# A change to a kernel

A Trainium2 kernel in Tile for eight cores. Each change is traced through the code before it is run; then its result is given, and at the end why.

## The inputs

From the reference program:

~~~python
D_MODEL = 2048
BATCH = 1
SEQ = 256
DEPTH = 2
PLE_DIM = 256
MIX_WIDTH = D_MODEL
DN_WIDTH = MIX_WIDTH // 2
HG_WIDTH = MIX_WIDTH - DN_WIDTH
DN_HEAD_DIM = 128
DN_HEADS = DN_WIDTH // DN_HEAD_DIM
HG_HEAD_DIM = 128
HG_HEADS = HG_WIDTH // HG_HEAD_DIM
CONV_WIDTH = 4
DN_CHUNK = 64
HG_CHUNK = 64
NORM_EPS = 1e-6
L2_EPS = 1e-6
SPLITS = (3 * DN_WIDTH, DN_WIDTH, DN_HEADS, DN_HEADS, HG_WIDTH, HG_WIDTH, HG_WIDTH, HG_WIDTH)
IN_WIDTH = sum(SPLITS)
kernel_name = "hybrid_gdn_hgrn2_parallel_heads"
_drawn_inputs = setup_float32
def setup_float32(seed: int = 0) -> dict:
    key = jax.random.key(0)
    ks = jax.random.split(key, 16)
    f32 = jnp.float32
    x = jax.random.normal(ks[0], (BATCH, SEQ, D_MODEL), f32)
    p = jax.random.normal(ks[1], (DEPTH, BATCH, SEQ, PLE_DIM), f32)
    norm_w = 1.0 + 0.02 * jax.random.normal(ks[2], (DEPTH, D_MODEL), f32)
    w_in = jax.random.normal(ks[3], (DEPTH, D_MODEL, IN_WIDTH), f32) * D_MODEL ** -0.5
    dn_conv_w = jax.random.normal(ks[4], (DEPTH, CONV_WIDTH, 3 * DN_WIDTH), f32) * CONV_WIDTH ** -0.5
    dn_A_log = jnp.log(jax.random.uniform(ks[5], (DEPTH, DN_HEADS), f32, 1.0, 16.0))
    dt = jnp.exp(jax.random.uniform(ks[6], (DEPTH, DN_HEADS), f32, np.log(1e-3), np.log(1e-1)))
    dn_dt_bias = dt + jnp.log(-jnp.expm1(-dt))
    dn_norm_w = 1.0 + 0.02 * jax.random.normal(ks[7], (DEPTH, DN_HEAD_DIM), f32)
    hg_lb_logits = 0.5 * jax.random.normal(ks[8], (DEPTH, HG_WIDTH), f32)
    hg_norm_w = 1.0 + 0.02 * jax.random.normal(ks[9], (DEPTH, HG_HEAD_DIM), f32)
    w_out = jax.random.normal(ks[10], (DEPTH, MIX_WIDTH, D_MODEL), f32) * MIX_WIDTH ** -0.5
    w_ple_up = jax.random.normal(ks[11], (DEPTH, PLE_DIM, D_MODEL), f32) * PLE_DIM ** -0.5
    w_ple_gate = jax.random.normal(ks[12], (DEPTH, D_MODEL, D_MODEL), f32) * D_MODEL ** -0.5
    final_norm_w = 1.0 + 0.02 * jax.random.normal(ks[13], (D_MODEL,), f32)
    return {"x": x, "p": p, "norm_w": norm_w, "w_in": w_in, "dn_conv_w": dn_conv_w,
            "dn_A_log": dn_A_log, "dn_dt_bias": dn_dt_bias, "dn_norm_w": dn_norm_w,
            "hg_lb_logits": hg_lb_logits, "hg_norm_w": hg_norm_w, "w_out": w_out,
            "w_ple_up": w_ple_up, "w_ple_gate": w_ple_gate, "final_norm_w": final_norm_w}
def setup_float32(seed=0):
    import zlib
    import numpy as np
    out = dict(_drawn_inputs(seed))
    spreads = {}
    factors = {'norm_w': 2.826,
     'dn_norm_w': 6.296,
     'hg_lb_logits': 3.452,
     'hg_norm_w': 6.043,
     'final_norm_w': 2.774}
    for name, (base, spread) in spreads.items():
        noise = np.random.default_rng([zlib.crc32(name.encode()), seed]).standard_normal(out[name].shape)
        drawn = base * np.exp(spread * noise) if base else spread * noise
        out[name] = __import__('jax').numpy.asarray(drawn.astype(out[name].dtype))
    for name, factor in factors.items():
        out[name] = (out[name] * factor).astype(out[name].dtype)
    return out
def setup_inputs():
    return {k: jnp.asarray(v).astype(jnp.bfloat16) for k, v in setup_float32(0).items()}
~~~

## The kernel

This version passes the check below. Parts that the changes do not touch are left out, as marked.

~~~python
from concourse import mybir
import concourse.bass as bass
import contextlib
F32 = mybir.dt.float32
BF = mybir.dt.bfloat16
I32 = mybir.dt.int32
ALU = mybir.AluOpType
ACT = mybir.ActivationFunctionType
ALL = ("core_a", "core_b", "hbm")
GROUPS = [list(range(8))]
EPS = 1e-6
SYNC = mybir.DependencyInfo(mybir.DependencyClass.Sync, mybir.DependencyReason.DATA)
def input_shard_spec():
# ... lines 14 to 20 left out
        "final_norm_w": (ALL,),
# ... lines 22 to 27 stand in the diff
class Thread:
    def __init__(self, gen, prio, t):
        self.gen, self.prio, self.t, self.req = gen, prio, t, None
class Sched:
# ... lines 32 to 35 left out
    def add(self, gen, prio=5, t=0.0):
        th = Thread(gen, prio, t)
        self.threads.append(th)
        self.step(th, None)
# ... lines 40 to 58 left out
    def run(self):
        while self.threads:
# ... lines 61 to 99 left out
            e0 = first.req[0]
            s, _, th = min((c for c in cand if c[2].req[0] == e0 and c[0] <= s0 + 0.2), key=lambda c: (c[1], c[0]))
            tok = None
            if len(th.req) > 2 and th.req[2] is not None:
# ... lines 104 to 110 stand in the diff
    ins = {k_: v_[tuple(slice(None) for _ in v_.shape)] for k_, v_ in ins.items()}
# ... lines 112 to 118 stand in the diff
def build(tc, nc, ins, out, es):
    V, S, G, T = nc.vector, nc.scalar, nc.gpsimd, nc.tensor
    cst = es.enter_context(tc.sbuf_pool(name="cst", bufs=1))
    wp = es.enter_context(tc.sbuf_pool(name="wp", bufs=1))
# ... lines 123 to 133 stand in the diff
    xs = sb.tile([128, 2, 2048], BF, name="xs", tag="b8a")
    x_ap = ins["x"][0].rearrange("(t p) d -> p t d", p=128)
    for t in range(2):
        nc.scalar.dma_start(out=xs[:, t, :], in_=x_ap[:, t, :])
# ... lines 138 to 146 left out
    def load_block(l, nm, half=None):
        ks = HALF[half]
        if nm in ("hf", "hi"):
# ... lines 150 to 157 left out
    def load_wide(which, l):
        src = ins["w_out" if which == "wo" else "w_ple_gate"]
# ... lines 160 to 163 left out
    def load_p(l):
        a = nc.sync.dma_start(out=pin[:, l, :, :], in_=ins["p"][l, 0].rearrange("(t p) d -> p t d", p=128))
        wu[l] = wp.tile([128, 2, 256], BF, name=f"wu{l}")
        b = nc.sync.dma_start(out=wu[l][:], in_=ins["w_ple_up"][l].rearrange("(k p) n -> p k n", p=128))
        return [a, b]
    def after(dmas, what):
        for d in dmas:
            tc.add_manual_dep(d.ins, what.ins.name, SYNC, reason="bulk load behind exchange")
# ... lines 172 to 185 left out
    for nm in ("q", "hf", "hi", "hq", "v", "hz", "z"):
        load_block(0, nm)
# ... lines 188 to 193 stand in the diff
        out=wba[1][:], in_=ins["w_in"][1, bass.ds(pid * 256, 256), 4096:4112].rearrange("(c p) n -> p c n", p=128)
    )
    fnw = sb.tile([128, 256], BF, name="fnw")
    ARR0 = {"k": 8.6, "ba": 9.7, "q": 13.5, "fi": 19.3, "hq": 22.2, "v": 25.1, "hz": 28.0, "z": 30.9}
# ... lines 198 to 201 left out
    one_c, eps_c, eps128_c = cc_[:, 0:1], cc_[:, 1:2], cc_[:, 2:3]
    ones_bf = cst.tile([128, 128], BF, name="ones_bf")
# ... lines 204 to 211 stand in the diff
    G.iota(si[:], pattern=[[0, 128]], base=0, channel_multiplier=1)
    idf = cst.tile([128, 128], F32, name="idf")
    V.tensor_tensor(idf[:], ri[:], si[:], op=ALU.is_equal)
    lm = cst.tile([128, 8, 128], BF, name="lm")
    V.tensor_copy(lm[:, 7, :], idf[:])
    idb = lm[:, 7, :]
# ... lines 218 to 226 left out
    for nm in ("k", "q", "v"):
        xpads[nm] = wk.tile([128, 260], BF, name=f"xpad{nm}")
        V.memset(xpads[nm][:, 0:3], 0.0)
    ss0 = sb.tile([128, 2], F32, name="ss0")
    sqj = sb.tile([128, 2048], BF, name="sqj", tag="Am")
# ... lines 232 to 253 stand in the diff
        yield ("at", 2.2)
        tok = yield ("P", 0.1, "i")
        nps = pi.tile([128, 16], BF, name="nps", tag="i")
        T.transpose(nps[:], vec[0:16, :], lm[0:16, 7, 0:16])
# ... lines 258 to 291 stand in the diff
        else:
            yield ("V", 0.6)
            V.tensor_tensor(
                hT0[:, 4 * q : 4 * q + 4, t * 128 : (t + 1) * 128], tp[:],
                nw0[:, 4 * q : 4 * q + 4].unsqueeze(2).to_broadcast([128, 4, 128]), op=ALU.mult,
# ... lines 297 to 301 left out
    def t_vc():
        yield ("at", 8.8)
        tok = yield ("P", 0.1, "c")
        vps = pc.tile([128, 48], BF, name="vps", tag="c")
        T.transpose(vps[:], vec[:], lm[0:48, 7, 0:48])
        yield ("V", 0.12)
# ... lines 308 to 328 stand in the diff
        yield ("V", 0.14)
        V.tensor_tensor(caus[:], ge[:, 0, :], idb, op=ALU.add)
        yield ("f", ev_lm)
    def t_cm():
# ... lines 333 to 347 stand in the diff
        yield ("f", ev_cm)
    def t_sc():
        m16 = cst.tile([128, 128], I32, name="m16")
# ... lines 351 to 385 left out
        tok = yield ("P", 0.3, "c")
# ... lines 387 to 391 left out
    def t_res():
        yield ("at", 33.0)
        for c in range(2):
            tok = yield ("P", 0.2, "c")
            tp = pc.tile([128, 256], BF, name="tpx", tag="c")
# ... lines 397 to 403 left out
    def layer(l):
        w = W[l]
        E = {}
        def ev(n):
# ... lines 408 to 415 stand in the diff
            evx = X["evx"]
            hk = [evx[:, k % 2, k // 2, :] for k in range(16)]
            rbc = sb.tile([128, 256], F32, name="rbc1")
            rcol = sb.tile([128, 2], F32, name="rcol1")
# ... lines 420 to 428 left out
        A = ctxA.__enter__()
        trig = {}
        def send(cc, slot, dst, src, key, delay=2.9, repeat="R p f -> S p R f"):
            inc = cc.remote_dma_broadcast_einops(dst, src, remote_sem=cc.sems[slot], repeat=repeat)
            trig[key] = cc.last_trigger
            cc.wait_inc(cc.sems[slot], inc, acquire=[dst])
        def t_proj():
            blocks = ["k", "ba", "q", "fi", "hq", "v", "hz", "z"]
            first = []
            for nm in blocks:
                if nm == "ba" and l == 1:
                    continue
                if l == 0:
                    yield ("at", ARR0[nm])
                else:
                    yield ("w", X["arr"][nm])
# ... lines 445 to 455 stand in the diff
                        g, e = kgroups[1]
                        yield ("w", e)
# ... lines 458 to 474 stand in the diff
                            )
# ... lines 476 to 496 stand in the diff
                return t_conv(nm, ps, tok)
# ... lines 498 to 500 left out
        def sigm(src, nm, tok=None, out=None):
            e = wk.tile([128, 256], F32, name=f"e_{nm}")
            yield ("A", 0.3)
# ... lines 504 to 511 stand in the diff
            S.activation(out, e[:], ACT.Exp, scale=-1.0)
# ... lines 513 to 517 left out
        At = wk.tile([128, 384], BF, name="At")
        Pt = wk.tile([128, 384], BF, name="Pt")
        vt = wk.tile([128, 2, 128], BF, name="vt")
        Xf = [None, None]
# ... lines 522 to 529 stand in the diff
            cp = pc.tile([128, 256], F32, name="cp", tag="c")
# ... lines 531 to 534 left out
            sg = wk.tile([128, 256], BF, name=f"s_{nm}")
# ... lines 536 to 569 left out
            xn = kn if nm == "k" else qn
# ... lines 571 to 573 left out
            if nm == "q":
# ... lines 575 to 579 left out
                yield ("w", ev("Dc"))
# ... lines 581 to 590 stand in the diff
                nr = 16
# ... lines 592 to 600 stand in the diff
                yield ("A", 0.31)
                S.activation(rbc[:], rbc[:], ACT.Exp, scale=-0.5)
# ... lines 603 to 618 stand in the diff
                yield ("V", 0.2)
                V.scalar_tensor_tensor(
                    jk2[:], rbc[:, t * 128 : (t + 1) * 128], 1.0, idf[:], op0=ALU.mult, op1=ALU.mult,
# ... lines 622 to 631 stand in the diff
            S.activation(ab[:], bas[:, 1, :], ACT.Abs, bias=dt_c)
            yield ("A", 0.31)
            S.activation(ab[:], ab[:], ACT.Exp, scale=-1.0)
            yield ("A", 0.4)
            S.activation(ab[:], ab[:], ACT.Ln, bias=one_c)
# ... lines 637 to 642 stand in the diff
            yield ("V", 0.6)
            V.tensor_tensor_scan(Sc[:], cc_[:, 0:1].to_broadcast([128, 256]), ab[:], 0.0, op0=ALU.mult, op1=ALU.add)
            scol = wk.tile([128, 2], F32, name="scol")
            for t in range(2):
                jk = wk.tile([128, 128], F32, name="jk")
                yield ("V", 0.2)
                V.scalar_tensor_tensor(
                    jk[:], Sc[:, t * 128 : (t + 1) * 128], 1.0, idf[:], op0=ALU.mult, op1=ALU.mult,
                    accum_out=scol[:, t : t + 1],
                )
            De = wk.tile([128, 384], F32, name="De")
            yield ("V", 0.26)
            V.tensor_scalar(De[:, 0:256], Sc[:], scol[:, 0:1], 0.0, op0=ALU.subtract, op1=ALU.max)
            yield ("V", 0.2)
            V.tensor_scalar(De[:, 256:384], Sc[:, 128:256], scol[:, 1:2], 0.0, op0=ALU.subtract, op1=ALU.max)
            yield ("A", 0.5)
            S.activation(Dc[:], De[:], ACT.Exp, scale=nexpA[:, l : l + 1])
            yield ("w", ev_lm)
            yield ("V", 0.14)
            V.tensor_tensor(Dc[:, 0:128], Dc[:, 0:128], caus[:], op=ALU.mult)
            yield ("V", 0.14)
            V.tensor_tensor(Dc[:, 256:384], Dc[:, 256:384], caus[:], op=ALU.mult)
            yield ("f", ev("Dc"))
        def t_at():
# ... lines 667 to 676 left out
            V.tensor_tensor(At[:], kkp[:], Dc[:], op=ALU.mult)
# ... lines 678 to 689 stand in the diff
            T.matmul(tps[:], BT[:, 0, :], idb, start=True, stop=True)
            XY = w2.tile([128, 2, 128], BF, name=f"XY{t}")
            yield ("V", 0.2)
            V.tensor_tensor(XY[:, 0, :], idb, tps[:], op=ALU.subtract)
            yield ("f", tok)
# ... lines 695 to 700 stand in the diff
                Tm = wk.tile([128, 128], BF, name=f"Tm{t}")
                yield ("A", 0.16)
                S.activation(Tm[:], tps[:], ACT.Copy)
# ... lines 704 to 720 left out
        ef = wk.tile([128, 2, 128], F32, name="ef")
        hv = wk.tile([128, 2, 128], BF, name="hv")
        nrc = wk.tile([128, 2], F32, name="nrc")
        hkk = wk.tile([128, 2, 128], BF, name="hkk")
        hq = wk.tile([128, 2, 128], BF, name="hq")
        EK = sb.tile([128, 2, 2, 8, 128], BF, name="EK", tag="b8a")
        EE, Kx = EK[:, 0], EK[:, 1]
        Qx = sb.tile([128, 2, 8, 128], BF, name="Qx", tag="Qx")
# ... lines 729 to 747 stand in the diff
            yield ("f", ev("nrc"))
        def t_hf():
            yield ("V", 0.2)
            V.tensor_scalar(ef[:], ef[:], 1e18, None, op0=ALU.min)
            l1 = wk.tile([128, 2, 128], F32, name="l1")
# ... lines 753 to 760 left out
            if l == 1:
                yield ("V", 0.34)
                V.tensor_tensor(ef[:], ef[:], lbb[:].unsqueeze(1).to_broadcast([128, 2, 128]), op=ALU.mult)
                l2 = wk.tile([128, 2, 128], F32, name="l2", tag="sgf")
# ... lines 765 to 775 stand in the diff
                    yield ("go", t_ep(t, half), 2)
            tok = yield ("P", 0.13, "c")
            ktp = pc.tile([128, 2, 128], BF, name="ktp", tag="c")
# ... lines 779 to 783 left out
            else:
                S.activation(hkk[:], ktp[:], ACT.Copy, scale=lbp[:, 0:1])
            yield ("f", tok, ev("hkk"))
# ... lines 787 to 796 stand in the diff
            left[f"E{t}"] -= 1
            if left[f"E{t}"] == 0:
                yield ("f", ev(f"E{t}"))
# ... lines 800 to 802 left out
                V.tensor_tensor(
                    Kx[:, t], EE[:, t], hkk[:, t, :].unsqueeze(1).to_broadcast([128, 8, 128]), op=ALU.mult
# ... lines 805 to 819 stand in the diff
            yield ("V", 0.6)
            V.tensor_tensor(
                Qx[:, t], EE[:, t], hq[:, t, :].unsqueeze(1).to_broadcast([128, 8, 128]), op=ALU.mult
# ... lines 823 to 849 left out
        def t_oh():
# ... lines 851 to 856 left out
            for i in range(8):
                T.matmul(oh[:, 128:256], hv[:, 1, :], Am[:, 1, i, :], start=i == 0, stop=False)
            T.matmul(oh[:, 128:256], hv[:, 0, :], Ax[:], start=False, stop=True)
            yield from t_tail(oh, tok, "h", pg, "g")
# ... lines 861 to 876 stand in the diff
            yield ("A", 0.31)
            S.activation(sq[:], o[:], ACT.Square)
# ... lines 879 to 896 left out
            if which == "h":
                send(A, 0, evyb[:], y[:], "yb")
                yield ("fd", ev("yb"), 2.6)
                if l == 0:
                    after([load_block(1, "k", 0), load_block(1, "k", 1)], trig["yb"])
# ... lines 902 to 909 stand in the diff
# ... lines 910 to 935 left out
# ... lines 936 to 943 stand in the diff
                for t in range(2):
                    T.transpose(tp[:, t * 128 : (t + 1) * 128], pin[:, l, t, kk * 128 : (kk + 1) * 128], idb)
# ... lines 946 to 948 left out
            for c in range(2):
                cs = slice(c * 128, (c + 1) * 128)
                tok = yield ("P", 0.25, "c")
                ups_ = pc.tile([128, 256], F32, name="upp", tag="c")
                for kk in range(2):
                    if l == 0:
                        T.matmul(ups_[:], wu[l][:, kk, cs], pT[:, l, kk, :], start=kk == 0, stop=kk == 1)
# ... lines 956 to 976 stand in the diff
                cs = slice(c * 128, (c + 1) * 128)
# ... lines 978 to 984 stand in the diff
            hb = wk.tile([128, 256], BF, name=f"hb{c}")
            if l == 0:
                yield ("w", ev_h0)
# ... lines 988 to 997 left out
            V.tensor_tensor(h1[:, c, :], ps[:], h[:, c, :], op=ALU.add)
            yield ("f", tok, ev(f"hh{c}"))
        B = {}
# ... lines 1001 to 1007 stand in the diff
                B["z"] = [sb.tile([128, 8, 258], BF, name=f"evz{t}") for t in range(2)]
# ... lines 1009 to 1025 stand in the diff
                        T.matmul(ps[:], evh[0][:, R, cs], wg[l][:, 2 * R, :], start=R == 0, stop=False)
            yield ("w", ev("h1"))
            for c in range(2):
                cs = slice(c * 128, (c + 1) * 128)
# ... lines 1030 to 1036 stand in the diff
                        T.matmul(ps[:], evh[1][:, R, cs], wg[l][:, 2 * R + 1, :], start=False, stop=R == 7)
                yield ("go", (t_x if l == 0 else t_fin)(c, ps, tok), 0)
# ... lines 1039 to 1044 left out
            hws = [wk.tile([128, 256], BF, name=f"hw{c}") for c in range(2)]
# ... lines 1046 to 1051 stand in the diff
            S.activation(upw[:, c, :], uph[:, c, :], ACT.Copy, scale=nw_c)
# ... lines 1053 to 1059 stand in the diff
            V.tensor_tensor(m_[:], th[:], upw[:, c, :], op=ALU.mult)
            yield ("V", 0.34)
            V.tensor_tensor(hws[c][:], m_[:], huw[:, c, :], op=ALU.add)
# ... lines 1063 to 1071 left out
        def t_b():
            yield ("w", ev("sq0"), ev("sq1"))
            tok = yield ("P", 0.5, "c")
            bss = pc.tile([16, 512], F32, name="bss", tag="c")
            for c in range(2):
# ... lines 1077 to 1083 stand in the diff
            send(B["cc"], 2, X["evb"][:], bsl[:], "b", repeat="R p f -> S (R p) f")
# ... lines 1085 to 1094 left out
        if l == 1:
            hu = sb.tile([128, 2, 256], F32, name="hut")
            of = sb.tile([128, 2, 8, 256], BF, name="of", tag="b8b")
        def t_hu():
            yield ("w", ev("hh0"), ev("hh1"))
            for t in range(2):
                tok = yield ("P", 0.3, "c")
# ... lines 1102 to 1114 stand in the diff
            V.tensor_tensor(m_[:], th[:], uph[:, t, :], op=ALU.mult)
            yield ("V", 0.34)
            V.tensor_tensor(m_[:], m_[:], hu[:, t, :], op=ALU.add)
# ... lines 1118 to 1143 left out
        def t_fin_a(t, evz, sst):
# ... lines 1145 to 1148 left out
                out=out[0, t * 128 : (t + 1) * 128, :], in_=of[:, t].rearrange("p r n -> p (r n)")
# ... lines 1150 to 1156 stand in the diff
            sch.add(t_vc(), 1)
            sch.add(t_sc(), 4)
            sch.add(t_lm(), 4)
            sch.add(t_cm(), 6)
            sch.add(t_res(), 8)
        t0 = 0.0
# ... lines 1163 to 1171 left out
        for t in range(2):
            for half in range(2):
                sch.add(t_am(t, half), 2, t0)
        sch.add(t_ax(), 2, t0)
# ... lines 1176 to 1181 stand in the diff
                sch.add(t_pre(c), 3, t0)
            sch.add(t_b(), 1, t0)
# ... lines 1184 to 1191 left out
~~~

## The check

Each version is built for the chip and then run in the instruction-level simulator with its race detector on. The run must end, and the outputs must be finite and agree with the reference within bounds. A version can fail by a data race, a semaphore race, a deadlock, NaN or inf, wrong values, a read of memory that it has not written, or a refusal by the build. The simulator fills memory that was never written with NaN and refuses most reads of bytes that still belong to an earlier tile. Tile gives a tile its slot at its first write; tiles of one tag take their slots in the order in which the code first writes them, while other ready work may be reordered; a deadlock over slots is found when the kernel is built. The race detector takes semaphore waits and drains, with what follows from them, as order. Queue order serves between TensorE's matmuls and transposes, except in the row-tile case below; on another engine it does not order a compute instruction's write after an earlier compute instruction's read, whatever the distance. It also counts as data races, when nothing orders them, two engines on one PSUM bank and 32-partition quadrant, reads included; two matmuls from different row tiles of one tiling mode into one bank and quadrant; and two Pool instructions in which different Q7 cores both read or both write the same 16 partitions, the cores being counted from each operand's start partition. A wait on an engine's compute instruction covers its earlier compute instructions. Most reads of SBUF or PSUM bytes last written under another tensor's name are refused, padding included.

## Change 1, to the kernel above

~~~diff
--- before.py
+++ after.py
@@ -22,6 +22,7 @@
     }
 OFF = {"q": 0, "k": 1024, "v": 2048, "z": 3072, "hq": 4112, "hf": 5136, "hi": 6160, "hz": 7184}
 LAT = 0.15
+ET = mybir.EngineType
 class Ev:
     def __init__(self, t=None):
         self.t = t
@@ -104,7 +105,7 @@
                 tok = Ev()
                 self.rings[th.req[2]][1].append(tok)
             self.clk[e0] = s + th.req[1]
-            th.t = s + th.req[1] + LAT
+            th.t = s + th.req[1] + (th.req[3] if len(th.req) > 3 else LAT)
             self.step(th, tok)
 def kernel(tc, ins, outs):
     nc = tc.nc
@@ -112,7 +113,7 @@
     with contextlib.ExitStack() as es:
         es.enter_context(
             tc.manual_schedule(
-                engines={mybir.EngineType.PE, mybir.EngineType.Activation, mybir.EngineType.DVE}
+                engines={ET.PE, ET.Activation, ET.DVE, ET.Pool}
             )
         )
         build(tc, nc, ins, outs[0], es)
@@ -123,11 +124,17 @@
     sb = es.enter_context(tc.sbuf_pool(name="sb", bufs=1))
     wk = es.enter_context(tc.sbuf_pool(name="wk", bufs=1))
     w2 = es.enter_context(tc.sbuf_pool(name="w2", bufs=2))
-    pm = es.enter_context(tc.psum_pool(name="pm", bufs=2))
+    pm = es.enter_context(tc.psum_pool(name="pm", bufs=1))
     pc = es.enter_context(tc.psum_pool(name="pc", bufs=2))
     pi = es.enter_context(tc.psum_pool(name="pi", bufs=2))
     pg = es.enter_context(tc.psum_pool(name="pg", bufs=2))
-    sch = Sched({"mm": 2, "c": 2, "i": 2, "g": 2})
+    sch = Sched({"mm": 4, "c": 2, "i": 2, "g": 2})
+    acc = [pm.tile([128, 2, 256], F32, name=f"acc{b}") for b in range(2)]
+    n_acc = [0]
+    def mm_slot():
+        i = n_acc[0]
+        n_acc[0] += 1
+        return acc[i % 2][:, (i // 2) % 2, :]
     S.preload_act_table_set("natural_log_exp_and_others")
     vec = sb.tile([48, 128], BF, name="vec")
     nc.sync.dma_start(out=vec[0:16, :], in_=ins["norm_w"][0].rearrange("(k p) -> k p", p=128))
@@ -188,6 +195,7 @@
     xo = sb.tile([128, 2, 256], BF, name="xo")
     nc.sync.dma_start(out=xo[:], in_=x_ap[:, :, bass.ds(pid * 256, 256)])
     load_wide("wo", 0)
+    load_p(0)
     load_wide("wg", 0)
     wba[1] = wp.tile([128, 2, 16], BF, name="wba1")
     nc.sync.dma_start(
@@ -204,8 +212,8 @@
     V.memset(ones_bf[:], 1.0)
     ones_f = cst.tile([128, 128], F32, name="ones_f")
     V.memset(ones_f[:], 1.0)
-    o16_f = cst.tile([128, 128], F32, name="o16_f")
-    V.memset(o16_f[:], 1.0 / 16)
+    o16_b = cst.tile([128, 128], BF, name="o16_b")
+    V.memset(o16_b[:], 1.0 / 16)
     ri = cst.tile([128, 128], I32, name="ri")
     G.iota(ri[:], pattern=[[1, 128]], base=0, channel_multiplier=0)
     si = cst.tile([128, 128], I32, name="si")
@@ -232,22 +240,23 @@
     hT0 = sb.tile([128, 16, 256], BF, name="hT0", tag="b8b")
     nw0 = cst.tile([128, 16], F32, name="nw0")
     rcol0 = sb.tile([128, 2], F32, name="rcol0")
-    dg0 = sb.tile([128, 2, 128], F32, name="dg0")
-    rbc0 = sb.tile([128, 256], F32, name="rbc0")
+    ssh = sb.tile([128, 2, 2], F32, name="ssh")
+    xn_ = sb.tile([128, 2, 2048], BF, name="xn_", tag="xn")
+    ev_xn = [Ev(), Ev()]
     ge = sb.tile([128, 8, 128], BF, name="ge", tag="Qx")
     caus = cst.tile([128, 128], BF, name="caus")
     vc = cst.tile([128, 48], F32, name="vc")
     diag = cst.tile([128, 24, 128], BF, name="diag")
     sc = cst.tile([128, 2, 2], F32, name="sc")
     nexpA = cst.tile([128, 2], F32, name="nexpA")
-    sel = cst.tile([128, 2, 128], F32, name="sel")
+    sel = cst.tile([128, 2, 128], BF, name="sel")
     cm = cst.tile([128, 9, 128], BF, name="cm")
     lbp = cst.tile([128, 2], F32, name="lbp")
     lbb = cst.tile([128, 128], F32, name="lbb")
     h_in = sb.tile([128, 2, 256], F32, name="h_0")
     pT = sb.tile([128, 2, 2, 256], BF, name="pT")
     vpid = nc.vector.partition_id()
-    ev_rbc0, ev_diag, ev_lm, ev_cm, ev_sc, ev_h0 = Ev(), [Ev(), Ev()], Ev(), Ev(), Ev(), Ev()
+    ev_diag, ev_lm, ev_cm, ev_sc, ev_h0 = [Ev(), Ev()], Ev(), Ev(), Ev(), Ev()
     ev_hT = [Ev() for _ in range(4)]
     hT_left = [[2] for _ in range(4)]
     def t_nw():
@@ -258,34 +267,41 @@
         yield ("V", 0.1)
         V.tensor_copy(nw0[:], nps[:])
         yield ("f", tok)
-    def t_sq():
-        for t in range(2):
-            yield ("at", 4.05 if t == 0 else 5.7)
-            yield ("A", 1.9)
-            S.activation(sqj[:], xs[:, t, :], ACT.Square, accum_out=ss0[:, t : t + 1])
+    def t_sq(t):
+        t0 = 4.05 if t == 0 else 5.7
+        yield ("go", t_sqv(t, t0), 0)
+        yield ("at", t0)
+        yield ("A", 1.05)
+        S.activation(sqj[:, 0:1024], xs[:, t, 0:1024], ACT.Square, accum_out=ssh[:, t, 0:1])
+        yield ("w", ev_ss[t])
+        yield ("V", 0.07)
+        V.tensor_tensor(ss0[:, t : t + 1], ssh[:, t, 0:1], ssh[:, t, 1:2], op=ALU.add)
         yield ("A", 0.19)
-        S.activation(rcol0[:], ss0[:], ACT.Ln, scale=1.0 / 2048, bias=eps_c)
+        S.activation(rcol0[:, t : t + 1], ss0[:, t : t + 1], ACT.Ln, scale=1.0 / 2048, bias=eps_c)
         yield ("A", 0.1)
-        S.activation(rcol0[:], rcol0[:], ACT.Exp, scale=-0.5)
-        for t in range(2):
-            yield ("V", 0.2)
-            V.tensor_scalar(dg0[:, t, :], idf[:], rcol0[:, t : t + 1], None, op0=ALU.mult)
-        tok = yield ("P", 0.9, "c")
-        rps = pc.tile([128, 256], F32, name="rps", tag="c")
-        T.matmul(rps[:], ones_f[:], dg0[:].rearrange("p t n -> p (t n)"), start=True, stop=True)
-        yield ("V", 0.34)
-        V.tensor_copy(rbc0[:], rps[:])
-        yield ("f", tok, ev_rbc0)
+        S.activation(rcol0[:, t : t + 1], rcol0[:, t : t + 1], ACT.Exp, scale=-0.5)
+        yield ("V", 0.6)
+        V.tensor_scalar(xn_[:, t, :], xs[:, t, :], rcol0[:, t : t + 1], None, op0=ALU.mult)
+        yield ("f", ev_xn[t])
+    ev_ss = [Ev(), Ev()]
+    def t_sqv(t, t0):
+        yield ("at", t0)
+        yield ("V", 1.1)
+        V.scalar_tensor_tensor(
+            sqj[:, 1024:2048], xs[:, t, 1024:2048], 1.0, xs[:, t, 1024:2048], op0=ALU.mult, op1=ALU.mult,
+            accum_out=ssh[:, t, 1:2],
+        )
+        yield ("f", ev_ss[t])
     def t_xpose(t, q):
-        yield ("at", 4.1 if t == 0 else 5.75)
+        yield ("w", ev_xn[t])
         pool, tag = ((pi, "i"), (pg, "g"))[q % 2]
         tok = yield ("P", 0.43, tag)
         tp = pool.tile([128, 4, 128], BF, name="tpx", tag=tag)
         for j in range(4):
-            T.transpose(tp[:, j, :], xs[:, t, (4 * q + j) * 128 : (4 * q + j + 1) * 128], idb)
-        if t == 1 and q == 3:
+            T.transpose(tp[:, j, :], xn_[:, t, (4 * q + j) * 128 : (4 * q + j + 1) * 128], idb)
+        if q % 2 == 1:
             for j in range(4):
-                yield ("A", 0.25)
+                yield ("A", 0.25, None, 0.0)
                 S.activation(
                     hT0[:, 4 * q + j, 128:256], tp[:, j, :], ACT.Copy, scale=nw0[:, 4 * q + j : 4 * q + j + 1]
                 )
@@ -308,21 +324,25 @@
         V.tensor_copy(vc[:], vps[:])
         yield ("f", tok)
         for i in (1, 4, 7, 10):
-            yield ("V", 0.17)
+            yield ("V", 0.17, None, 0.0)
             V.tensor_scalar(diag[:, i, :], idb, vc[:, 16 + i : 17 + i], None, op0=ALU.mult)
         yield ("f", ev_diag[0])
-        for i in range(12, 24):
-            G.tensor_scalar(diag[:, i, :], idf[:], vc[:, 16 + i : 17 + i], None, op0=ALU.mult)
+        yield ("go", t_diag3(), 12)
         yield ("go", t_diag2(), 4)
         yield ("go", t_lb(), 9)
     def t_diag2():
         for i in (0, 3, 6, 9, 2, 5, 8, 11):
-            yield ("A", 0.29)
+            yield ("A", 0.29, None, 0.0)
             S.activation(diag[:, i, :], idb, ACT.Copy, scale=vc[:, 16 + i : 17 + i])
         yield ("f", ev_diag[1])
+    def t_diag3():
+        yield ("at", 30.0)
+        for i in range(12, 24):
+            yield ("G", 0.6, None, 0.0)
+            G.tensor_scalar(diag[:, i, :], idf[:], vc[:, 16 + i : 17 + i], None, op0=ALU.mult)
     def t_lm():
         for i in range(8):
-            yield ("V", 0.14)
+            yield ("V", 0.14, None, 0.0)
             V.tensor_scalar(ge[:, i, :], xf[:], float(2**i), None, op0=ALU.is_ge)
         yield ("V", 0.53)
         V.tensor_tensor(lm[:, 0:7, :], ge[:, 0:7, :], ge[:, 1:8, :], op=ALU.subtract)
@@ -333,15 +353,15 @@
         bi = cst.tile([128, 128], I32, name="bi")
         ne = cst.tile([128, 128], F32, name="ne")
         for i in range(7):
-            yield ("V", 0.14)
+            yield ("V", 0.14, None, 0.0)
             V.tensor_scalar(bi[:], ri[:], i, 1, op0=ALU.logical_shift_right, op1=ALU.bitwise_and)
-            yield ("V", 0.2)
+            yield ("V", 0.2, None, 0.0)
             V.tensor_tensor(ne[:], up_[:], bi[:], op=ALU.not_equal)
-            yield ("V", 0.2)
+            yield ("V", 0.2, None, 0.0)
             V.scalar_tensor_tensor(
                 cm[:, i if i < 4 else i + 1, :], xr[:], float(2**i), ne[:], op0=ALU.is_lt, op1=ALU.mult
             )
-        yield ("V", 0.14)
+        yield ("V", 0.14, None, 0.0)
         V.tensor_copy(cm[:, 4, :], up_[:])
         yield ("V", 0.14)
         V.tensor_scalar(cm[:, 8, :], up_[:], -1.0, 1.0, op0=ALU.mult, op1=ALU.add)
@@ -408,8 +428,8 @@
             return E.setdefault(n, Ev())
         if l == 0:
             hk = [hT0[:, k, :] for k in range(16)]
-            rbc, rcol = rbc0, rcol0
-            E["rbc"], E["rcol"] = ev_rbc0, ev_rbc0
+            rbc = rcol = None
+            E["rbc"] = E["rcol"] = Ev(0.0)
             h = h_in
             kgroups = [(list(range(4 * q, 4 * q + 4)), ev_hT[q]) for q in range(4)]
         else:
@@ -445,11 +465,11 @@
                 if l == 1 and nm in ("k", "q"):
                     g, e = kgroups[0]
                     yield ("w", e)
-                    tok = yield ("P", 0.25, "mm")
-                    ps = pm.tile([128, 256], F32, name="pp", tag="mm")
+                    tok = yield ("P", 0.25, "mm", 0.0)
+                    ps = mm_slot()
                     for i, k in enumerate(g):
                         if i and i % 2 == 0:
-                            yield ("P", 0.25)
+                            yield ("P", 0.25, None, 0.0)
                         T.matmul(ps[:], w[nm][:, k, :], hk[k], start=i == 0, stop=False)
                     first.append((nm, ps, tok))
                     if nm == "q":
@@ -458,17 +478,17 @@
                         for nm_, ps, tok in first:
                             for i, k in enumerate(g):
                                 if i % 2 == 0:
-                                    yield ("P", 0.25)
+                                    yield ("P", 0.25, None, 0.0 if i < 6 else LAT)
                                 T.matmul(ps[:], w[nm_][:, k, :], hk[k], start=False, stop=i == 7)
                             yield ("go", consume(nm_, ps, tok), PR[nm_])
                     continue
                 if nm == "fi":
                     for t in range(2):
-                        tok = yield ("P", 0.25, "mm")
-                        ps = pm.tile([128, 2, 128], F32, name="pp", tag="mm")
+                        tok = yield ("P", 0.25, "mm", 0.0)
+                        ps = mm_slot().rearrange("p (a b) -> p a b", a=2)
                         for i, k in enumerate(korder):
                             if i and i % 2 == 0:
-                                yield ("P", 0.25)
+                                yield ("P", 0.25, None, 0.0 if i < 14 else LAT)
                             T.matmul(
                                 ps[:], hk[k][:, t * 128 : (t + 1) * 128], w["fi"][:, k, :, :],
                                 start=i == 0, stop=i == 15,
@@ -476,21 +496,22 @@
                         yield ("go", t_fi(t, ps, tok), PR["fi"])
                     continue
                 if nm == "ba":
-                    tok = yield ("P", 0.22, "c")
+                    tok = yield ("P", 0.22, "c", 0.0)
                     ps = pc.tile([16, 256], F32, name="bp", tag="c")
                 else:
                     if l == 0 and nm == "k":
                         yield ("w", ev_hT[0])
-                    tok = yield ("P", 0.22, "mm")
-                    ps = pm.tile([128, 256], F32, name="pp", tag="mm")
+                    tok = yield ("P", 0.22, "mm", 0.0)
+                    ps = mm_slot()
                 for i, k in enumerate(korder):
                     if l == 0 and nm == "k" and i % 4 == 0:
                         yield ("w", ev_hT[i // 4])
                     if i and i % 2 == 0:
-                        yield ("P", 0.22)
+                        yield ("P", 0.22, None, 0.0 if i < 14 else LAT)
                     lhs = wba[0][:, k, :] if nm == "ba" else w[nm][:, k, :]
                     T.matmul(ps[:], lhs, hk[k], start=i == 0, stop=i == 15)
                 yield ("go", t_ba(ps, tok) if nm == "ba" else consume(nm, ps, tok), PR[nm])
+            yield ("f", ev("proj"))
         PR = {"k": 1, "ba": 1, "q": 3, "fi": 2, "hq": 2, "v": 3, "hz": 4, "z": 4}
         def consume(nm, ps, tok):
             if nm in ("k", "q", "v"):
@@ -504,8 +525,12 @@
             S.activation(e[:], src, ACT.Exp, scale=-1.0)
             if tok is not None:
                 yield ("f", tok)
-            yield ("V", 0.2)
-            V.tensor_scalar(e[:], e[:], 1e18, None, op0=ALU.min)
+            if nm in ("q", "v", "hz", "z"):
+                yield ("G", 0.6)
+                G.tensor_scalar(e[:], e[:], 1e18, None, op0=ALU.min)
+            else:
+                yield ("V", 0.2)
+                V.tensor_scalar(e[:], e[:], 1e18, None, op0=ALU.min)
             yield ("A", 0.4)
             S.activation(e[:], e[:], ACT.Ln, bias=one_c)
             yield ("A", 0.31)
@@ -522,8 +547,12 @@
         def t_conv(nm, ps, tok):
             xpad = xpads[nm]
             yield ("w", ev("rbc"))
-            yield ("V", 0.34)
-            V.tensor_tensor(xpad[:, 3:259], ps[:], rbc[:], op=ALU.mult)
+            if l == 0:
+                yield ("A", 0.3)
+                S.activation(xpad[:, 3:259], ps[:], ACT.Copy)
+            else:
+                yield ("V", 0.34)
+                V.tensor_tensor(xpad[:, 3:259], ps[:], rbc[:], op=ALU.mult)
             yield ("f", tok)
             yield ("w", ev_diag[0] if nm == "k" else ev_diag[1])
             tok = yield ("P", 0.5, "c")
@@ -581,10 +610,11 @@
                 yield ("V", 0.47)
                 V.tensor_tensor(Pt[:], qkp[:], Dc[:], op=ALU.mult)
                 yield ("f", tok, ev("Pt"))
-        bas = wk.tile([128, 2, 256], F32, name="bas")
+        bas = wk.tile([128, 2, 256], F32, name="bas") if l == 1 else None
+        batok, barel = [], [2]
         def t_ba(ps, tok):
             if l == 0:
-                src = sb.tile([16, 256], F32, name="ba0")
+                src = sb.tile([16, 256], BF, name="ba0")
                 yield ("V", 0.34)
                 V.tensor_copy(src[:], ps[:])
                 yield ("f", tok)
@@ -592,9 +622,9 @@
             else:
                 src = X["evb"]
                 nr = 128
-                tok = yield ("P", 0.5, "c")
+                tok = yield ("P", 0.14, "c")
                 rps = pc.tile([128, 256], F32, name="rps", tag="c")
-                T.matmul(rps[:], o16_f[:], src[:, 256:512], start=True, stop=True)
+                T.matmul(rps[:], o16_b[:], src[:, 256:512], start=True, stop=True)
                 yield ("A", 0.36)
                 S.activation(rbc[:], rps[:], ACT.Ln, scale=1.0 / 2048, bias=eps_c)
                 yield ("f", tok)
@@ -603,16 +633,21 @@
                 yield ("f", ev("rbc"))
                 yield ("go", t_rcol(), 2)
             yield ("w", ev_sc)
-            tok = yield ("P", 1.0, "c")
+            tok = yield ("P", 0.27, "c")
+            batok.append(tok)
             bap = pc.tile([128, 2, 256], F32, name="bap", tag="c")
             for g in range(2):
                 T.matmul(bap[:, g, :], sel[0:nr, g, :], src[:, 0:256], start=True, stop=True)
+            if l == 0:
+                yield ("go", t_beta(bap), 2)
+                yield from t_decay(bap)
+                return
             yield ("w", ev("rbc"))
             yield ("V", 0.6)
             V.tensor_tensor(bas[:], bap[:], rbc[:].unsqueeze(1).to_broadcast([128, 2, 256]), op=ALU.mult)
             yield ("f", tok)
-            yield ("go", t_beta(), 2)
-            yield from t_decay()
+            yield ("go", t_beta(bas), 2)
+            yield from t_decay(bas)
         def t_rcol():
             for t in range(2):
                 jk2 = wk.tile([128, 128], F32, name="jk2")
@@ -622,10 +657,15 @@
                     accum_out=rcol[:, t : t + 1],
                 )
             yield ("f", ev("rcol"))
-        def t_beta():
+        def ba_done():
+            barel[0] -= 1
+            return barel[0] == 0 and l == 0
+        def t_beta(bas):
             yield from sigm(bas[:, 0, :], "b", None, beta[:])
+            if ba_done():
+                yield ("f", batok[0])
             yield ("f", ev("beta"))
-        def t_decay():
+        def t_decay(bas):
             dt_c = sc[:, 1, l : l + 1]
             ab = wk.tile([128, 256], F32, name="ab")
             yield ("A", 0.4)
@@ -637,6 +677,8 @@
             rl = wk.tile([128, 256], F32, name="rl")
             yield ("V", 0.27)
             V.tensor_scalar(rl[:], bas[:, 1, :], dt_c, 0.0, op0=ALU.add, op1=ALU.max)
+            if ba_done():
+                yield ("f", batok[0])
             yield ("V", 0.34)
             V.tensor_tensor(ab[:], ab[:], rl[:], op=ALU.add)
             Sc = wk.tile([128, 256], F32, name="Sc")
@@ -678,12 +720,20 @@
             yield ("f", tok)
             for t in range(2):
                 yield ("go", t_inv(t), 0)
+        def t_bt(t, BT):
+            yield ("G", 1.3)
+            G.tensor_tensor(
+                BT[:, 3:7, :], At[:, t * 256 : t * 256 + 128].unsqueeze(1).to_broadcast([128, 4, 128]),
+                lm[:, 3:7, :], op=ALU.mult,
+            )
+            yield ("f", ev(f"BT{t}"))
         def t_inv(t):
             BT = wk.tile([128, 7, 128], BF, name=f"BT{t}")
-            yield ("V", 0.54)
+            yield ("go", t_bt(t, BT), 0)
+            yield ("V", 0.3)
             V.tensor_tensor(
-                BT[:], At[:, t * 256 : t * 256 + 128].unsqueeze(1).to_broadcast([128, 7, 128]),
-                lm[:, 0:7, :], op=ALU.mult,
+                BT[:, 0:3, :], At[:, t * 256 : t * 256 + 128].unsqueeze(1).to_broadcast([128, 3, 128]),
+                lm[:, 0:3, :], op=ALU.mult,
             )
             tok = yield ("P", 0.07, "i")
             tps = pi.tile([128, 128], F32, name="tps", tag="i")
@@ -695,6 +745,8 @@
             yield ("V", 0.14)
             V.tensor_tensor(XY[:, 1, :], idb, BT[:, 0, :], op=ALU.subtract)
             for i in range(1, 7):
+                if i == 3:
+                    yield ("w", ev(f"BT{t}"))
                 tok = yield ("P", 0.07, "i")
                 tps = pi.tile([128, 128], F32, name="tps", tag="i")
                 T.matmul(tps[:], BT[:, i, :], XY[:, 0, :], start=True, stop=True)
@@ -729,19 +781,21 @@
         Am = sb.tile([128, 2, 8, 128], BF, name="Am", tag="Am")
         Ax = wk.tile([128, 128], BF, name="Ax")
         nh = wk.tile([128, 2, 128], BF, name="nh")
-        nl = wk.tile([128, 2, 128], BF, name="nl")
         left = {"fi": 2, "E0": 2, "E1": 2, "am": 5}
         def t_fi(t, ps, tok):
             yield ("w", ev("nrc"))
+            yield ("A", 0.25, None, 0.0)
+            S.activation(ef[:, t, :], ps[:, 0, :], ACT.Exp, scale=nrc[:, t : t + 1] if l else -1.0)
             yield ("A", 0.25)
-            S.activation(ef[:, t, :], ps[:, 0, :], ACT.Exp, scale=nrc[:, t : t + 1])
-            yield ("A", 0.25)
-            S.activation(hv[:, t, :], ps[:, 1, :], ACT.Copy, scale=rcol[:, t : t + 1])
+            S.activation(hv[:, t, :], ps[:, 1, :], ACT.Copy, scale=rcol[:, t : t + 1] if l else 1.0)
             yield ("f", tok)
             left["fi"] -= 1
             if left["fi"] == 0:
                 yield from t_hf()
         def t_nrc():
+            if l == 0:
+                yield ("f", ev("nrc"))
+                return
             yield ("w", ev("rcol"))
             yield ("V", 0.07)
             V.tensor_scalar(nrc[:], rcol[:], -1.0, None, op0=ALU.mult)
@@ -765,11 +819,10 @@
                 yield ("A", 0.4)
                 S.activation(l2[:], ef[:], ACT.Ln, bias=one_c)
                 yield ("V", 0.34)
-                V.tensor_tensor(l1[:], l1[:], l2[:], op=ALU.subtract)
-            yield ("V", 0.2)
-            V.tensor_copy(nh[:], l1[:])
-            yield ("V", 0.34)
-            V.tensor_tensor(nl[:], l1[:], nh[:], op=ALU.subtract)
+                V.tensor_tensor(nh[:], l1[:], l2[:], op=ALU.subtract)
+            else:
+                yield ("V", 0.2)
+                V.tensor_copy(nh[:], l1[:])
             yield ("f", ev("nl"))
             for t in range(2):
                 for half in range(2):
@@ -787,10 +840,9 @@
         def t_ep(t, half):
             yield ("w", ev_cm)
             c0 = 4 * half + (1 if half and t else 0)
-            tok = yield ("P", 0.53, "g")
+            tok = yield ("P", 0.27, "g")
             ep = pg.tile([128, 4, 128], F32, name="ep", tag="g")
-            T.matmul(ep[:], nh[:, t, :], cm[:, c0 : c0 + 4, :], start=True, stop=False)
-            T.matmul(ep[:], nl[:, t, :], cm[:, c0 : c0 + 4, :], start=False, stop=True)
+            T.matmul(ep[:], nh[:, t, :], cm[:, c0 : c0 + 4, :], start=True, stop=True)
             yield ("A", 0.48)
             S.activation(EE[:, t, half * 4 : half * 4 + 4, :], ep[:], ACT.Exp, scale=-1.0)
             yield ("f", tok)
@@ -805,15 +857,19 @@
                 )
                 yield ("f", ev(f"K{t}"))
         def t_hq(ps, tok):
-            hqs = wk.tile([128, 256], F32, name="hqs")
-            yield ("w", ev("rbc"))
-            yield ("V", 0.34)
-            V.tensor_tensor(hqs[:], ps[:], rbc[:], op=ALU.mult)
-            yield ("f", tok)
+            hqs = ps
+            if l == 1:
+                hqs = wk.tile([128, 256], F32, name="hqs")
+                yield ("w", ev("rbc"))
+                yield ("V", 0.34)
+                V.tensor_tensor(hqs[:], ps[:], rbc[:], op=ALU.mult)
+                yield ("f", tok)
             sg = wk.tile([128, 256], BF, name="s_hq")
             yield from sigm(hqs[:], "hq", None, sg[:])
             yield ("V", 0.34)
             V.tensor_tensor(hq[:].rearrange("p t n -> p (t n)"), hqs[:], sg[:], op=ALU.mult)
+            if l == 0:
+                yield ("f", tok)
             yield ("f", ev("hq"))
         def t_qx(t):
             yield ("w", ev("hq"))
@@ -861,16 +917,21 @@
         zg = {}
         def t_z(nm, ps, tok):
             zs = wk.tile([128, 256], F32, name=f"zs{nm}")
-            yield ("w", ev("rbc"))
-            yield ("V", 0.34)
-            V.tensor_tensor(zs[:], ps[:], rbc[:], op=ALU.mult)
-            yield ("f", tok)
+            zi = ps
+            if l == 1:
+                zi = zs
+                yield ("w", ev("rbc"))
+                yield ("V", 0.34)
+                V.tensor_tensor(zs[:], ps[:], rbc[:], op=ALU.mult)
+                yield ("f", tok)
             sg = wk.tile([128, 256], BF, name=f"s_{nm}")
-            yield from sigm(zs[:], nm, None, sg[:])
+            yield from sigm(zi[:], nm, None, sg[:])
             wcol = (44 if nm == "hz" else 42) + l
             yield ("V", 0.34)
-            V.scalar_tensor_tensor(zs[:], zs[:], vc[:, wcol : wcol + 1], sg[:], op0=ALU.mult, op1=ALU.mult)
+            V.scalar_tensor_tensor(zs[:], zi[:], vc[:, wcol : wcol + 1], sg[:], op0=ALU.mult, op1=ALU.mult)
             zg[nm] = zs
+            if l == 0:
+                yield ("f", tok)
             yield ("f", ev("z" + nm))
         def t_tail(o, tok, which, pool, tag):
             sq = wk.tile([128, 256], BF, name=f"osq{which}")
@@ -902,8 +963,6 @@
             else:
                 send(A, 1, evya[:], y[:], "ya")
                 yield ("fd", ev("ya"), 2.6)
-                if l == 0:
-                    after(load_p(0), trig["ya"])
         def t_u():
             yield ("w", ev("X0"), ev("vt"))
             U = wk.tile([128, 2, 128], BF, name="U")
@@ -936,8 +995,9 @@
             yield from t_tail(od, tok, "d", pi, "i")
         uph = wk.tile([128, 2, 256], F32, name="uph")
         def t_up():
-            yield ("w", ev("ya"))
-            yield ("at", 0)
+            yield ("at", 36.0 if l == 0 else 0.0)
+            if l == 1:
+                yield ("w", ev("X0"))
             for kk in range(2):
                 tok = yield ("P", 0.2, "c")
                 tp = pc.tile([128, 256], BF, name="tpx", tag="c")
@@ -956,21 +1016,21 @@
                     else:
                         T.matmul(ups_[:], pT[:, l, kk, cs], wu[l][:, kk, :], start=kk == 0, stop=kk == 1)
                 yield ("A", 0.3)
-                S.activation(uph[:, c, :], ups_[:], ACT.Copy)
+                S.activation(uph[:, c, :], ups_[:], ACT.Copy, scale=0.5)
                 yield ("f", tok)
             yield ("f", ev("up"))
         h1 = sb.tile([128, 2, 256], F32, name=f"h1_{l}", tag="h1")
         def t_out():
             held = []
-            yield ("w", ev("yb"))
+            yield ("w", ev("yb"), ev("proj"))
             for c in range(2):
                 cs = slice(c * 128, (c + 1) * 128)
-                tok = yield ("P", 0.25, "mm")
-                ps = pm.tile([128, 256], F32, name="pp", tag="mm")
+                tok = yield ("P", 0.25, "mm", 0.0)
+                ps = mm_slot()
                 held.append((ps, tok))
                 for R in range(8):
                     if R and R % 2 == 0:
-                        yield ("P", 0.25)
+                        yield ("P", 0.25, None, 0.0 if R < 6 else LAT)
                     T.matmul(ps[:], wo[l][:, 8 + R, cs], evyb[:, R, :], start=R == 0, stop=False)
             yield ("w", ev("ya"))
             for c in range(2):
@@ -978,7 +1038,7 @@
                 ps, tok = held[c]
                 for R in range(8):
                     if R % 2 == 0:
-                        yield ("P", 0.25)
+                        yield ("P", 0.25, None, 0.0 if R < 6 else LAT)
                     T.matmul(ps[:], wo[l][:, R, cs], evya[:, R, :], start=False, stop=R == 7)
                 yield ("go", t_h(c, ps, tok), 0)
         def t_h(c, ps, tok):
@@ -1001,7 +1061,7 @@
         def open_b():
             if l == 0:
                 evx = sb.tile([128, 2, 8, 256], BF, name="evx", tag="b8b")
-                evb = sb.tile([128, 512], F32, name="evb")
+                evb = sb.tile([128, 512], BF, name="evb")
                 X["evx"], X["evb"] = evx, evb
                 shared = [evx[:], evb[:]]
             else:
@@ -1009,17 +1069,25 @@
                 shared = [B["z"][0][:], B["z"][1][:]]
             B["ctx"] = tc.collective(replica_groups=GROUPS, shared_outs=shared, sems=3 if l == 0 else 2)
             B["cc"] = B["ctx"].__enter__()
+        def t_tab():
+            yield ("w", ev("ya"))
+            yield ("A", 1.3)
+            S.preload_act_table_set("exp_and_others")
+        def t_tab2():
+            yield ("w", ev("th0"), ev("th1"))
+            yield ("A", 1.3)
+            S.preload_act_table_set("natural_log_exp_and_others")
         def t_gate():
             held = []
             yield ("w", ev("h0"))
             for c in range(2):
                 cs = slice(c * 128, (c + 1) * 128)
-                tok = yield ("P", 0.25, "mm")
-                ps = pm.tile([128, 256], F32, name="pp", tag="mm")
+                tok = yield ("P", 0.25, "mm", 0.0)
+                ps = mm_slot()
                 held.append((ps, tok))
                 for R in range(8):
                     if R and R % 2 == 0:
-                        yield ("P", 0.25)
+                        yield ("P", 0.25, None, 0.0 if R < 6 else LAT)
                     if l == 0:
                         T.matmul(ps[:], wg[l][:, 2 * R, cs], evh[0][:, R, :], start=R == 0, stop=False)
                     else:
@@ -1030,7 +1098,7 @@
                 ps, tok = held[c]
                 for R in range(8):
                     if R % 2 == 0:
-                        yield ("P", 0.25)
+                        yield ("P", 0.25, None, 0.0 if R < 6 else LAT)
                     if l == 0:
                         T.matmul(ps[:], wg[l][:, 2 * R + 1, cs], evh[1][:, R, :], start=False, stop=R == 7)
                     else:
@@ -1046,6 +1114,8 @@
         def t_pre(c):
             nw_c = vc[:, 40 + c : 41 + c]
             yield ("w", ev(f"hh{c}"), ev("up"))
+            yield ("V", 0.34)
+            V.tensor_tensor(h1[:, c, :], h1[:, c, :], uph[:, c, :], op=ALU.add)
             yield ("A", 0.36)
             S.activation(huw[:, c, :], h1[:, c, :], ACT.Copy, scale=nw_c)
             yield ("A", 0.36)
@@ -1053,7 +1123,9 @@
             yield ("f", ev(f"pre{c}"))
         def t_x(c, ps, tok):
             th = wk.tile([128, 256], F32, name=f"th{c}")
-            yield from sigm(ps[:], f"g{c}", tok, th[:])
+            yield ("A", 0.3)
+            S.activation(th[:], ps[:], ACT.Tanh, scale=0.5)
+            yield ("f", tok, ev(f"th{c}"))
             yield ("w", ev(f"pre{c}"))
             m_ = wk.tile([128, 256], F32, name=f"m{c}")
             yield ("V", 0.34)
@@ -1077,7 +1149,7 @@
                 T.matmul(bss[:, 0:256], wba[1][:, c, :], hws[c][:], start=c == 0, stop=c == 1)
             for c in range(2):
                 T.matmul(bss[:, 256:512], ones_bf[:, 0:16], sqn[:, c, :], start=c == 0, stop=c == 1)
-            bsl = sb.tile([16, 512], F32, name="bsl")
+            bsl = sb.tile([16, 512], BF, name="bsl")
             yield ("V", 0.6)
             V.tensor_copy(bsl[:], bss[:])
             yield ("f", tok)
@@ -1102,13 +1174,16 @@
                 tp = pc.tile([128, 256], F32, name="tpf", tag="c")
                 for c in range(2):
                     T.transpose(tp[:, c * 128 : (c + 1) * 128], h1[:, c, t * 128 : (t + 1) * 128], idf[:])
-                yield ("A", 0.3)
-                S.activation(hu[:, t, :], tp[:], ACT.Copy)
+                yield ("w", ev("up"))
+                yield ("V", 0.34)
+                V.tensor_tensor(hu[:, t, :], tp[:], uph[:, t, :], op=ALU.add)
                 yield ("f", tok)
             yield ("f", ev("hu"))
         def t_fin(t, ps, tok):
             th = wk.tile([128, 256], F32, name=f"th{t}")
-            yield from sigm(ps[:], f"g{t}", tok, th[:])
+            yield ("A", 0.3)
+            S.activation(th[:], ps[:], ACT.Tanh, scale=0.5)
+            yield ("f", tok, ev(f"th{t}"))
             yield ("w", ev("hu"), ev("up"))
             m_ = wk.tile([128, 256], F32, name=f"m{t}")
             yield ("V", 0.34)
@@ -1150,7 +1225,8 @@
             )
         if l == 0:
             sch.add(t_nw(), 0)
-            sch.add(t_sq(), 0)
+            for t in range(2):
+                sch.add(t_sq(t), 0)
             for t in range(2):
                 for q in range(4):
                     sch.add(t_xpose(t, q), 1)
@@ -1176,6 +1252,8 @@
         sch.add(t_oh(), 1, t0)
         sch.add(t_up(), 7, t0)
         sch.add(t_out(), 4, t0)
+        sch.add(t_tab(), 0, t0)
+        sch.add(t_tab2(), 0, t0)
         sch.add(t_gate(), 4, t0)
         if l == 0:
             for c in range(2):
~~~

### Trace

1. Hunks in order.
- `ET` alias; optional fourth request field sets the wake delay; Pool joins `manual_schedule`.
- `pm` goes to bufs=1 with two persistent `acc` tiles [128,2,256] F32 and `mm_slot`; ring "mm" goes to 4.
- `load_p(0)` moves to the front; `o16_b`, `sel`, `ba0`, `evb`, `bsl` become BF.
- `dg0` and `rbc0` go; `ssh`, `xn_` and `ev_xn` come.
- `t_sq` is split over ACT and DVE, per t; `t_xpose` reads `xn_`, and its ACT branch condition changes from `t == 1 and q == 3` to `q % 2 == 1`.
- `t_diag3` runs on Pool; yields get zero delays.
- Layer 0 loses `rbc`/`rcol`; projections use `mm_slot`; `ev("proj")` is new.
- `sigm` clamps four names on Pool; `t_conv`, `t_hq`, `t_z`, `t_fi`, `t_nrc` take layer-0 forms; `bap` is read directly in layer 0.
- `BT` is split between DVE and Pool; `nl` goes.
- `uph` is halved; Tanh replaces the gate's sigmoid; two table preloads are added; `uph` is added into `h1` and `hu`.

2. PSUM space and slots. `acc0` and `acc1` hold 2 x 256 x 4 = 2048 bytes each, one bank each. `pm` 2, `pc` 2, `pi` 2, `pg` 2 make 8 banks, which is what exists. `mm_slot` gives i=0 acc0 half 0, i=1 acc1 half 0, i=2 acc0 half 1, i=3 acc1 half 1, i=4 acc0 half 0 again. Is the half reused too early? The ring has 4 tokens; the ring's own lines are left out, but the tokens are freed after the last read (`t_hq`, `t_z` and `t_fi` each yield `("f", tok)` after it).

3. Accumulation bits in a shared bank. The Trainium skill's PSUM page says a starting matmul clears the written-bits over its whole 2 KiB bank on the quadrants it writes, so two groups open in one bank and quadrant, each begun by a starting matmul, would lose a partial sum. Which groups are open together? In layer 1, k's first group and q's first group: consecutive slots, hence different banks. `t_out` holds c=0 and c=1, again consecutive, and opens after `ev("proj")`, so no projection group is open beside it. `t_gate` waits for `ev("h0")`, which follows the end of `t_out`'s c=0 group, but c=1 is possibly still open. `t_out` runs its c=1 second half only after `yield ("go", t_h(0...))`. `h0` comes from an exchange; moreover `h0` needs `hb0` sent. The lines of that event are left out, so this point is not settled from the printed text, though an exchange takes far longer than the four 0.25 steps in between. A matmul writing one half while ACT or DVE reads the other is a same-bank pair inside one tensor, and bank-level dependencies inside one tensor are added automatically.

4. `t_sq`. For t=0 ACT squares `xs[:, 0, 0:1024]` into `ssh[:,0,0:1]`; `t_sqv` covers 1024:2048 into `ssh[:,0,1:2]` and frees `ev_ss[0]`. The sum waits for `ev_ss[0]`, and both columns are written before it. `rcol0[:, 0:1]` is then Ln'd and Exp'd, and DVE writes `xn_[:, 0, :]` in full before `ev_xn[0]`. t=1 is the same with column 1. `xn_[:, t, :]` is thus completely written before any transpose of that t, as `yield ("w", ev_xn[t])` closes.

5. `t_xpose`. The else branch writes `hT0[:, 4 * q : 4 * q + 4, t * 128 : (t + 1) * 128]`, with t in the index. The ACT branch writes
`hT0[:, 4 * q + j, 128:256], tp[:, j, :]`
with constant columns. Under the old condition the branch ran only for t == 1, where 128:256 is t's range. Under `if q % 2 == 1:` it runs for t=0 as well. By hand:
- t=0, q=0: DVE writes chunks 0..3, columns 0:128.
- t=0, q=1: ACT writes chunks 4..7, columns 128:256.
- t=0, q=2: DVE writes chunks 8..11, columns 0:128.
- t=0, q=3: ACT writes chunks 12..15, columns 128:256.
- t=1, q=0 and 2: DVE writes columns 128:256.
- t=1, q=1 and 3: ACT writes chunks 4..7 and 12..15, columns 128:256 again.

So which instruction writes `hT0[:, 4:8, 0:128]` and `hT0[:, 12:16, 0:128]`? None of those printed; `hT0` is declared with no memset in the lines shown, and the branch's columns are the only ones for odd q. Lines 297 to 301 follow the else write and are left out, but the write itself for both branches is visible.

6. Does a reader reach these bytes? `hT_left = [[2] for _ in range(4)]` counts two finished transposes per q, whatever columns they hit, so nothing in that count can notice the missing columns. Layer 0 sets `hk = [hT0[:, k, :] for k in range(16)]`, all 256 columns. `t_proj` for "k" reaches i=4, waits `ev_hT[1]`, then issues `T.matmul(ps[:], lhs, hk[k], ...)` with `ps` 256 wide. Its moving operand covers 0:128 of chunk 4, never written. `hT0` is the first printed tile of tag "b8b" (`evx` and `of` come later), so no other tile's values are shown underneath; the bytes are the simulator's NaN fill. Certain on every schedule, and very early.

7. Remaining places, briefly.
- `nrc` is unwritten in layer 0, but `t_fi` uses `-1.0` there.
- `bap` in layer 0: `barel` starts at 2, and `ba_done` frees the token on the second call, after the reads of both halves.
- `BT[:, 3:7, :]` by Pool is awaited at `if i == 3`. All operands of Pool's compute instructions are SBUF: `At`, `lm`, `BT`, `e`, `idf`, `vc`, `diag`, `ri`, `si`. All start at partition 0, so Q7 cores keep their own 16 partitions.
- `sel` and `src` in `t_ba` are both BF; `o16_b` with `evb` too.
- Tanh: sigmoid(x) = 0.5(1 + tanh(x/2)); `uph` is scaled by 0.5, and adding `uph` plus th times `uph` gives the right product.
- `clk` for "G" lies in left-out lines.
- SBUF grows by 8 KiB for `xn_` and shrinks by about 5.75 KiB through `dg0`, `rbc0`, `nl` and the BF tiles; the total cannot be formed.

8. Weighing. The constant `128:256` under the widened condition leaves half of eight chunks of `hT0` unwritten, and the k projection reads them. This is met before any result, on every schedule. The NaN that would spread through layer 0 is its consequence, and the unresolved point on gate banks in step 3 comes far later. Forecast: the version should fail first by reading memory that was never written, with NaN as the nearest alternative label.

Verdict before the run: it reads memory that it has not written, or goes out of bounds (chance of passing: 2 in 100).

### Result

The version read memory that it had not written, or went out of bounds.

~~~text
concourse.bass_interp.WorkerFailure: Worker process crashed during simulation: 2 (exit code 1), 3 (exit code 1), 4 (exit code 1), 5 (exit code 1), 7 (exit code 1), 8 (exit code 1)
Worker 2 raised RuntimeError: Attempt to read data for sbuf tensor hT0_205 (id: 41) accessed memory that's partially uninitialized
(The other workers' errors are in this exception's `raised`, and on stderr.)
~~~

## Trying a fix

Step 5 of the trace already found this fault, and step 6 its reader. The message names `hT0_205` as partially uninitialized. That is `hT0`, whose columns 0:128 stay unwritten in chunks 4 to 7 and 12 to 15, because the ACT branch keeps `128:256` under `if q % 2 == 1:`.

~~~diff
--- before.py
+++ after.py
@@ -304,5 +304,6 @@
                 yield ("A", 0.25, None, 0.0)
                 S.activation(
-                    hT0[:, 4 * q + j, 128:256], tp[:, j, :], ACT.Copy, scale=nw0[:, 4 * q + j : 4 * q + j + 1]
+                    hT0[:, 4 * q + j, t * 128 : (t + 1) * 128], tp[:, j, :], ACT.Copy,
+                    scale=nw0[:, 4 * q + j : 4 * q + j + 1],
                 )
         else:
~~~

With t in the index, the four odd-q calls write both halves of their chunks, as the DVE branch does for even q, so `hT0` is whole before the projections read it. No tile, slot or count changes. The risk is a second fault hidden so far: the shared `acc` banks, where a starting matmul clears the other half's written-bits, the left-out lines of the scheduler, or the bf16 rounding of the exchanged sums. Chance of passing: 80 in 100.

The patched version passed the check.

The pass confirms that the four odd-`q` calls now fill both column halves of `hT0` before layer 0 reads them, which cures the fault. The patch adds no order and gives up no part of the change: ACT still evacuates the odd-`q` transposes. It does not prove the shared `acc` banks or the bf16 sums beyond this check's inputs and schedule, and the patched version was not run on a chip.

## Why change 1 failed

The rule that decides the case comes from the check's description: SBUF that was never written holds NaN fill, and most reads of it, this matmul's among them, are refused. Before the change `if t == 1 and q == 3:` let only t=1 reach the constant slice, so its columns were the right ones. The count in `hT_left` carries no column information and could not hold the reader back. By the code a chip would be harmed (not run): the matmuls would take whatever those SBUF bytes held in place of values of the first 128 tokens.

The trace in hindsight. Step 5 decided it by running both t and all four q by hand, and step 6 carried the gap to a reader; both hold. The eight chunks of step 8 and the 8 KiB and 5.75 KiB of step 7 recount correctly. Three points rested on left-out lines: step 2 on the ring's code, step 6 on `korder` for which chunk is read at i=4 and on lines 297 to 301 for how `hT_left` is counted down, and step 7 on `clk` for "G". Step 3 left open whether a gate group starts in the bank of an unfinished `t_out` group; the patched version has the same code there and passed in the simulator, which follows the written-bits, but the deciding lines are left out and it was not run on a chip.

To carry over. When a branch condition is widened so that more loop indices enter it, check every constant slice in its body that was right only for the index the old condition allowed, and list the destination bytes each index now writes.
